# A change to a kernel

A Trainium2 kernel in Tile for eight cores. Each change is traced through the code before it is run; then its result is given, and at the end why.

## The reference

~~~python
import math
import jax, jax.numpy as jnp
from jax import lax
import numpy as np
D_MODEL = 1024
BATCH = 1
SEQ = 1024
DEPTH = 2
N_A_LAYERS = DEPTH // 2
N_B_LAYERS = DEPTH - N_A_LAYERS
CONV_WIDTH = 31
N_HEADS = 16
HEAD_DIM = D_MODEL // N_HEADS
D_FF = 4 * D_MODEL
D_PLE = 256
Q_BLOCK = 128
EPS = 1e-6
NEG_BIG = -1e30
kernel_name = "yoco_conformer_fox_hybrid"
def rmsnorm(x, g):
    xf = x.astype(jnp.float32)
    y = xf * lax.rsqrt(jnp.mean(xf * xf, axis=-1, keepdims=True) + EPS)
    return (y * g.astype(jnp.float32)).astype(x.dtype)
def layernorm(x, g, b):
    xf = x.astype(jnp.float32)
    mu = jnp.mean(xf, axis=-1, keepdims=True)
    xc = xf - mu
    var = jnp.mean(xc * xc, axis=-1, keepdims=True)
    y = xc * lax.rsqrt(var + EPS)
    return (y * g.astype(jnp.float32) + b.astype(jnp.float32)).astype(x.dtype)
def conformer_conv(hn, w_pw1, b_pw1, w_dw, b_dw, ln_g, ln_b, w_pw2, b_pw2):
    u = hn @ w_pw1 + b_pw1
    a, g = jnp.split(u, 2, axis=-1)
    u = a * jax.nn.sigmoid(g)
    kern = w_dw[:, None, :].astype(u.dtype)
    u = lax.conv_general_dilated(
        u, kern, window_strides=(1,), padding=((CONV_WIDTH - 1, 0),),
        dimension_numbers=("NWC", "WIO", "NWC"),
        feature_group_count=D_MODEL) + b_dw
    u = layernorm(u, ln_g, ln_b)
    u = jax.nn.silu(u)
    return u @ w_pw2 + b_pw2
def shared_kv(h, kv_norm, w_kvf, b_f):
    B, S, _ = h.shape
    u = rmsnorm(h, kv_norm) @ w_kvf
    k = u[..., :D_MODEL].reshape(B, S, N_HEADS, HEAD_DIM)
    v = u[..., D_MODEL:2 * D_MODEL].reshape(B, S, N_HEADS, HEAD_DIM)
    f_logit = (u[..., 2 * D_MODEL:] + b_f).astype(jnp.float32)
    log_f = jax.nn.log_sigmoid(f_logit)
    c = jnp.cumsum(log_f, axis=1)
    return k, v, jnp.transpose(c, (0, 2, 1))
def fox_attention(hn, w_q, w_o, k, v, c_bhs):
    B, S, _ = hn.shape
    nb = S // Q_BLOCK
    q = (hn @ w_q).reshape(B, S, N_HEADS, HEAD_DIM) * (HEAD_DIM ** -0.5)
    qb = jnp.transpose(q.reshape(B, nb, Q_BLOCK, N_HEADS, HEAD_DIM), (1, 0, 2, 3, 4))
    cb = jnp.transpose(c_bhs.reshape(B, N_HEADS, nb, Q_BLOCK), (2, 0, 1, 3))
    k_pos = jnp.arange(S)
    def one_block(args):
        q_blk, c_blk, i = args
        s = jnp.einsum("bqhd,bkhd->bhqk", q_blk, k,
                       preferred_element_type=jnp.float32)
        bias = c_blk[:, :, :, None] - c_bhs[:, :, None, :]
        q_pos = i * Q_BLOCK + jnp.arange(Q_BLOCK)
        causal = k_pos[None, :] <= q_pos[:, None]
        s = jnp.where(causal, s + bias, NEG_BIG)
        pr = jax.nn.softmax(s, axis=-1)
        return jnp.einsum("bhqk,bkhd->bqhd", pr.astype(v.dtype), v)
    o = lax.map(one_block, (qb, cb, jnp.arange(nb)))
    o = jnp.transpose(o, (1, 0, 2, 3, 4)).reshape(B, S, D_MODEL)
    return o @ w_o
def setup_float32(seed: int = 0) -> dict:
    key = jax.random.key(0)
    ks = jax.random.split(key, 32)
    f32 = jnp.float32
    nrm = lambda k, shape, scale: (jax.random.normal(k, shape, f32) * scale)
    gain = lambda k, shape: 1.0 + 0.05 * jax.random.normal(k, shape, f32)
    D = D_MODEL
    x = jax.random.normal(ks[0], (BATCH, SEQ, D), f32)
    p = jax.random.normal(ks[1], (DEPTH, BATCH, SEQ, D_PLE), f32)
    mix_norm = gain(ks[2], (DEPTH, D))
    conv_w_pw1 = nrm(ks[3], (N_A_LAYERS, D, 2 * D), D ** -0.5)
    conv_b_pw1 = nrm(ks[4], (N_A_LAYERS, 2 * D), 0.02)
    conv_w_dw = nrm(ks[5], (N_A_LAYERS, CONV_WIDTH, D), CONV_WIDTH ** -0.5)
    conv_b_dw = nrm(ks[6], (N_A_LAYERS, D), 0.02)
    conv_ln_g = gain(ks[7], (N_A_LAYERS, D))
    conv_ln_b = nrm(ks[8], (N_A_LAYERS, D), 0.02)
    conv_w_pw2 = nrm(ks[9], (N_A_LAYERS, D, D), 0.5 * D ** -0.5)
    conv_b_pw2 = nrm(ks[10], (N_A_LAYERS, D), 0.02)
    kv_norm = gain(ks[11], (D,))
    w_kvf = jnp.concatenate([
        nrm(ks[12], (D, 2 * D), D ** -0.5),
        nrm(ks[13], (D, N_HEADS), 0.1 * D ** -0.5),
    ], axis=1)
    b_f = jax.random.uniform(ks[14], (N_HEADS,), f32, 1.0, 6.0)
    attn_w_q = nrm(ks[15], (N_B_LAYERS, D, D), D ** -0.5)
    attn_w_o = nrm(ks[16], (N_B_LAYERS, D, D), 0.5 * D ** -0.5)
    ffn_norm = gain(ks[17], (DEPTH, D))
    ffn_w1 = nrm(ks[18], (DEPTH, D, D_FF), D ** -0.5)
    ffn_w2 = nrm(ks[19], (DEPTH, D_FF, D), 0.5 * D_FF ** -0.5)
    ple_norm = gain(ks[20], (DEPTH, D))
    ple_w_gate = nrm(ks[21], (DEPTH, D, D), D ** -0.5)
    ple_w_proj = nrm(ks[22], (DEPTH, D_PLE, D), 0.5 * D_PLE ** -0.5)
    final_norm = gain(ks[23], (D,))
    return {"x": x, "p": p, "mix_norm": mix_norm,
            "conv_w_pw1": conv_w_pw1, "conv_b_pw1": conv_b_pw1,
            "conv_w_dw": conv_w_dw, "conv_b_dw": conv_b_dw,
            "conv_ln_g": conv_ln_g, "conv_ln_b": conv_ln_b,
            "conv_w_pw2": conv_w_pw2, "conv_b_pw2": conv_b_pw2,
            "kv_norm": kv_norm, "w_kvf": w_kvf, "b_f": b_f,
            "attn_w_q": attn_w_q, "attn_w_o": attn_w_o,
            "ffn_norm": ffn_norm, "ffn_w1": ffn_w1, "ffn_w2": ffn_w2,
            "ple_norm": ple_norm, "ple_w_gate": ple_w_gate, "ple_w_proj": ple_w_proj,
            "final_norm": final_norm}
def reference_float32(x, p, mix_norm, conv_w_pw1, conv_b_pw1, conv_w_dw, conv_b_dw,
              conv_ln_g, conv_ln_b, conv_w_pw2, conv_b_pw2, kv_norm, w_kvf, b_f,
              attn_w_q, attn_w_o, ffn_norm, ffn_w1, ffn_w2, ple_norm, ple_w_gate,
              ple_w_proj, final_norm):
    h = x
    k = v = c_bhs = None
    for i in range(DEPTH):
        hn = rmsnorm(h, mix_norm[i])
        if i < N_A_LAYERS:
            h = h + conformer_conv(hn, conv_w_pw1[i], conv_b_pw1[i], conv_w_dw[i],
                                   conv_b_dw[i], conv_ln_g[i], conv_ln_b[i],
                                   conv_w_pw2[i], conv_b_pw2[i])
        else:
            j = i - N_A_LAYERS
            if j == 0:
                k, v, c_bhs = shared_kv(h, kv_norm, w_kvf, b_f)
            h = h + fox_attention(hn, attn_w_q[j], attn_w_o[j], k, v, c_bhs)
        hn = rmsnorm(h, ffn_norm[i])
        h = h + jnp.square(jax.nn.relu(hn @ ffn_w1[i])) @ ffn_w2[i]
        gate = jax.nn.sigmoid(rmsnorm(h, ple_norm[i]) @ ple_w_gate[i])
        h = h + gate * (p[i] @ ple_w_proj[i])
    return rmsnorm(h, final_norm)
_drawn_inputs = setup_float32
def setup_float32(seed=0):
    import zlib
    import numpy as np
    out = dict(_drawn_inputs(seed))
    spreads = {}
    factors = {'mix_norm': 3.218,
     'conv_b_pw1': 7.937,
     'conv_b_dw': 4.478,
     'conv_ln_g': 3.157,
     'conv_ln_b': 8.0,
     'conv_b_pw2': 2.761,
     'kv_norm': 6.634,
     'ple_norm': 8.0}
    for name, (base, spread) in spreads.items():
        noise = np.random.default_rng([zlib.crc32(name.encode()), seed]).standard_normal(out[name].shape)
        drawn = base * np.exp(spread * noise) if base else spread * noise
        out[name] = __import__('jax').numpy.asarray(drawn.astype(out[name].dtype))
    for name, factor in factors.items():
        out[name] = (out[name] * factor).astype(out[name].dtype)
    return out
def setup_inputs():
    return {k: jnp.asarray(v).astype(jnp.bfloat16) for k, v in setup_float32(0).items()}
def reference(**inputs):
    out = reference_float32(**{k: v.astype(jnp.float32) for k, v in inputs.items()})
    return jax.tree.map(lambda v: v.astype(jnp.bfloat16), out)
~~~

## The kernel

This version passes the check below. Parts that the changes do not touch are left out, as marked.

~~~python
import numpy as np
import ml_dtypes
import concourse.bass as bass
from concourse import mybir
from concourse.libnrt import PhysicalAddress, get_dma_mask_from_physical, logical_to_physical_core_id, TRN2_NUM_CORES_PER_NODE
dt = mybir.dt
BF = dt.bfloat16
FH = dt.float16
F32 = dt.float32
AF = mybir.ActivationFunctionType
ALU = mybir.AluOpType
AX = mybir.AxisListType
NODE = TRN2_NUM_CORES_PER_NODE
EPS = 1e-6
NEG = -1e30
R8 = ("core_a", "core_b", "hbm")
def input_shard_spec():
    return {
        "p": (None, None, R8, None),
        "ffn_w1": (None, None, "hbm"),
        "ffn_w2": (None, "hbm", None),
    }
def _mates(arm):
    first = arm.logical - arm.logical % 8
    return [logical_to_physical_core_id(first % NODE + r, arm.node_id_4, trn_type="TRN2") for r in range(8)]
def kernel(tc, ins, outs):
    nc = tc.nc
    out = outs[0]
    PE, V, A, P = nc.tensor, nc.vector, nc.scalar, nc.gpsimd
    bf = ml_dtypes.bfloat16
    eye = np.eye(128, dtype=np.float32)
    causal = np.where(np.arange(128)[None, :] <= np.arange(128)[:, None], 0.0, NEG).astype(np.float32)
    delta = np.tile(np.eye(32, dtype=np.float32), (4, 1))
    cst_np = np.concatenate([eye, causal, causal.T, delta], axis=1).astype(bf)
    cst_d = nc.inline_tensor(np.ascontiguousarray(cst_np), name="cst_bf")
    tri_np = 0.0625 * np.concatenate([np.triu(np.ones((128, 128), np.float32)), np.ones((128, 128), np.float32)], axis=1)
    tri_d = nc.inline_tensor(np.ascontiguousarray(tri_np.astype(np.float32)), name="cst_tri")
    NB = 9
    DEPTH = 3
    from contextlib import ExitStack
    with ExitStack() as es:
        sb = es.enter_context(tc.sbuf_pool(name="sb", bufs=1))
        wp = es.enter_context(tc.sbuf_pool(name="wp", bufs=NB))
        wk = es.enter_context(tc.sbuf_pool(name="wk", bufs=2))
        pools = {}
        def open_psum(name, bufs):
            pools["cm"] = tc.psum_pool(name=name, bufs=bufs, reuse_waits="tile")
            pools["p"] = pools["cm"].__enter__()
        def close_psum():
            pools["cm"].__exit__(None, None, None)
        open_psum("ps0", 8)
        es.enter_context(tc.manual_schedule())
        def bank(dtype=F32, tag="bank", bufs=None):
            kw = {} if bufs is None else {"bufs": bufs}
            return pools["p"].tile([128, 512 if dtype == F32 else 1024], dtype, name="bank", tag=tag, **kw)
        w3 = lambda ap: ap.rearrange("(k p) c -> p k c", p=128)
        chunks = []
        def add(key, shp, parts, gate=None):
            chunks.append((key, shp, parts, gate))
        def add_cols(key, ap, c0):
            v = w3(ap)[:, :, c0:c0 + 512]
            add(key, [128, 8, 512], [((slice(4 * i, 4 * i + 4), slice(None)), v[:, 4 * i:4 * i + 4, :]) for i in range(2)])
        def add_rows(key, ap, r0):
            v = ap[r0:r0 + 512, :].rearrange("(k p) c -> p k c", p=128)
            add(key, [128, 4, 1024], [((slice(2 * i, 2 * i + 2), slice(None)), v[:, 2 * i:2 * i + 2, :]) for i in range(2)])
        pw1 = w3(ins["conv_w_pw1"][0])
        for c in range(4):
            add(("pw1", c), [128, 8, 512], [((slice(None), slice(256 * i, 256 * i + 256)), pw1[:, :, 1024 * i + 256 * c:1024 * i + 256 * c + 256]) for i in range(2)])
        for c in range(2):
            add_cols(("p2", c), ins["conv_w_pw2"][0], 512 * c)
        def add_ffn(l):
            for c in range(4):
                add_cols(("w1", l, c), ins["ffn_w1"][l], 512 * c)
            v = ins["ple_w_proj"][l].rearrange("(k p) c -> p k c", p=128)
            add(("pj", l), [128, 2, 1024], [((slice(None), slice(None)), v)])
            for c in range(4):
                add_rows(("w2", l, c), ins["ffn_w2"][l], 512 * c)
            for c in range(2):
                add_cols(("wg", l, c), ins["ple_w_gate"][l], 512 * c)
        add_ffn(0)
        for nm in ("k", "q", "v"):
            for c in range(2):
                if nm == "q":
                    add_cols(("q", c), ins["attn_w_q"][0], 512 * c)
                else:
                    add_cols((nm, c), ins["w_kvf"], (0 if nm == "k" else 1024) + 512 * c)
        for c in range(2):
            add_cols(("wo", c), ins["attn_w_o"][0], 512 * c)
        add_ffn(1)
        order = [c[0] for c in chunks]
# ... lines 91 to 95 left out
        def dep(a, b):
            tc.add_manual_dep(a.ins, b.ins.name, mybir.DependencyInfo(mybir.DependencyClass.Sync, mybir.DependencyReason.DATA), reason="pace")
        def load_upto(n):
            while pos[0] < min(n, len(chunks)):
                key, shp, parts, _ = chunks[pos[0]]
                t = wp.tile(shp, BF, name="w", tag="w")
                for (ks, cs), src in parts:
                    d = nc.sync.dma_start(out=t[:, ks, cs], in_=src)
                    if len(issued) >= DEPTH:
                        dep(d, issued[-DEPTH])
# ... lines 106 to 112 left out
        LIMIT = [4]
        def W(key):
            load_upto(min(order.index(key) + NB, LIMIT[0]))
            return loaded[key]
        half = sb.tile([128, 1], F32, name="half")
        V.memset(half[:], -0.5)
        epst = sb.tile([128, 1], F32, name="epst")
        V.memset(epst[:], EPS)
        junk = sb.tile([128, 1024], BF, name="junk")
        def act_table(f):
            A.activation(junk[:, 0:1], half[:], f)
        act_table(AF.Sigmoid)
        wsrc = sb.tile([128, 512], BF, name="wsrc")
        V.memset(wsrc[:], 0.0)
        def warm(n):
            b = bank()
            for i in range(n):
                PE.matmul(b[:], lhsT=wsrc[:, 0:128], rhs=wsrc[:], start=True, stop=True)
        warm(3)
        x = sb.tile([128, 1024], BF, name="x")
        xh = sb.tile([32, 1024], BF, name="xh")
        pid = nc.sync.partition_id()
        nc.sync.dma_start(out=x[:], in_=ins["x"][0, bass.ds(pid * 128, 128), :])
        nc.sync.dma_start(out=xh[:], in_=ins["x"][0, bass.ds((pid + 7) % 8 * 128 + 96, 32), :])
        cst = sb.tile([128, 416], BF, name="cst")
        rows1 = sb.tile([32, 128], BF, name="rows1")
        rows2 = sb.tile([56, 128], BF, name="rows2")
        r2 = lambda ap: ap.rearrange("(a b) -> a b", b=128)
        r3 = lambda ap: ap.rearrange("l (a b) -> (l a) b", b=128)
        nc.sync.dma_start(out=cst[:], in_=cst_d[:])
        A.dma_start(out=rows1[0:16, :], in_=r3(ins["mix_norm"]))
        A.dma_start(out=rows1[16:32, :], in_=r2(ins["conv_b_pw1"][0]))
        wdw = sb.tile([31, 1024], BF, name="wdw")
        A.dma_start(out=wdw[:], in_=ins["conv_w_dw"][0])
        bdw = sb.tile([1, 1024], BF, name="bdw")
        bp2 = sb.tile([1, 1024], BF, name="bp2")
        ptok = sb.tile([128, 2, 256], BF, name="ptok")
        wf = sb.tile([128, 8, 16], BF, name="wf")
        bfb = sb.tile([128, 16], BF, name="bfb")
        tri = sb.tile([128, 256], F32, name="tri")
        fnb = sb.tile([128, 1024], BF, name="fnb")
        S_ = nc.sync.dma_start
        small += [
            lambda: None,
            lambda: S_(out=bdw[:], in_=ins["conv_b_dw"][0:1, :]),
            lambda: S_(out=rows2[0:8, :], in_=r2(ins["conv_ln_g"][0])),
            lambda: S_(out=rows2[8:16, :], in_=r2(ins["conv_ln_b"][0])),
            lambda: S_(out=rows2[24:40, :], in_=r3(ins["ffn_norm"])),
            lambda: S_(out=rows2[40:56, :], in_=r3(ins["ple_norm"])),
            lambda: (S_(out=rows2[16:24, :], in_=r2(ins["kv_norm"][:])), S_(out=bp2[:], in_=ins["conv_b_pw2"][0:1, :])),
            lambda: S_(out=ptok[:], in_=ins["p"][:, 0].rearrange("l t c -> t l c")),
            lambda: S_(out=wf[:], in_=w3(ins["w_kvf"])[:, :, 2048:2064]),
            lambda: S_(out=bfb[:], in_=ins["b_f"][:].partition_broadcast(128)),
            lambda: S_(out=tri[:], in_=tri_d[:]),
            lambda: S_(out=fnb[:], in_=ins["final_norm"][:].partition_broadcast(128)),
        ]
        ident = cst[:, 0:128]
        maskS = cst[:, 128:256]
        maskT = cst[:, 256:384]
        dl = cst[:, 384:416]
        identh = sb.tile([128, 128], FH, name="identh")
        onesf = tri[:, 128:256]
        load_upto(2)
        M = sb.tile([128, 32, 156], FH, name="M")
        V.memset(M[:, :, 155:156], 0.0)
        uT = sb.tile([128, 8, 160], FH, name="uT")
        kaug = [sb.tile([128, 1024], FH, name=f"kaug{i}") for i in range(2)]
        QA = sb.tile([128, 2, 1024], FH, name="QA")
        qaug = [QA[:, i, :] for i in range(2)]
        vaug = sb.tile([128, 8, 2, 65], FH, name="vaug")
        V.memset(vaug[:, :, :, 64:65], 1.0)
        X1 = sb.tile([128, 64 + 48], FH, name="X1")
        P.memset(X1[:], 0.0)
        X2 = sb.tile([128, 64 + 80], FH, name="X2")
        P.memset(X2[:], 16.0)
        onesr = sb.tile([1, 128], BF, name="onesr")
        P.memset(onesr[:], 1.0)
        fpad = sb.tile([128, 24], F32, name="fpad")
        V.memset(fpad[:, 0:8], 0.0)
        frecv = fpad[:, 8:24].rearrange("p (r n) -> p r n", n=2)
        fsc = [sb.tile([128, 24], F32, name=f"fsc{i}") for i in range(3)]
        for t in fsc:
            V.memset(t[:, 0:8], 0.0)
        orecv = sb.tile([128, 8, 128], FH, name="orecv")
        hTo = [sb.tile([128, 8, 128], FH, name=f"hTo{l}") for l in range(2)]
        prt = [sb.tile([128, 1024], BF, name=f"prt{l}") for l in range(2)]
        fin = sb.tile([128, 6, 1024], BF, name="fin")
        relay = sb.tile([128, 1024], BF, name="relay")
        h = sb.tile([128, 1024], FH, name="h")
        c1_ = sb.tile([128, 32], F32, name="c1_")
        c2_ = sb.tile([128, 56], F32, name="c2_")
# ... lines 204 to 207 left out
        def bcast(moves, recvs):
            s = sems.pop(0)
            tot = 0
            for (out_ap, in_ap, kw) in moves:
                tot += cc.remote_dma_broadcast_einops(out_ap, in_ap, remote_sem=s, **kw)
            return lambda: cc.wait_inc(s, tot, acquire=recvs)
        def pair(dst, src):
            s = sems.pop(0)
            for arm in tc.SwitchCoreId([mybir.EngineType.Pool], n=NODE):
                me = arm.logical % 8
                pa = PhysicalAddress.from_phys(_mates(arm)[me ^ 1])
                cc.remote_dma(dst, src, remote_sem=s, pid=pa.pnc, routing_id=pa.rid, dma_engine_mask=0xffff)
            return lambda: cc.wait_inc(s, 16, acquire=[dst])
        def p2p(me, ms_, to, dst, src, sem, n=None):
            m = get_dma_mask_from_physical(ms_[me], ms_[to])
            es_ = [e for e in range(16) if m >> e & 1][:n]
            pa = PhysicalAddress.from_phys(ms_[to])
            cc.remote_dma(dst, src, remote_sem=sem, pid=pa.pnc, routing_id=pa.rid, dma_engine_mask=sum(1 << e for e in es_))
        hmask = sb.tile([128, 1], F32, name="hmask")
        for arm in tc.SwitchCoreId([mybir.EngineType.Pool], n=NODE):
            P.memset(hmask[:], 0.0 if arm.logical % 8 == 0 else 1.0)
        def rstd_of(a, b, name):
            t = wk.tile([128, 1], F32, name="var", tag="var" + name)
            P.tensor_tensor(t[:], a, b, ALU.add)
            r = wk.tile([128, 1], F32, name="rstd", tag="rstd" + name)
            P.tensor_tensor(r[:], t[:], half[:], ALU.pow)
            return r
        def square(src, name, scale=1.0 / 32.0):
            ms = wk.tile([128, 1], F32, name="ms", tag="ms" + name)
            n = src.shape[-1]
            A.activation(junk[:, 0:n], src, AF.Square, scale=scale, accum_out=ms[:])
            return ms
        def mse(parts, eps, name):
            t = wk.tile([128, 1], F32, name="mse", tag="mse" + name)
            if len(parts) == 1:
                V.tensor_scalar(t[:], parts[0][:], eps, None, ALU.add)
            else:
                V.tensor_scalar(t[:], parts[0][:], parts[1][:], eps, ALU.add, ALU.add)
            return t
        def tblk(src, ks, dtype=FH):
            bs = []
            for par in range(2):
                b = bank(dtype)
                bs.append(b)
                for i, k in enumerate(ks[par::2]):
                    PE.transpose(b[:, 128 * i:128 * i + 128], src[:, 128 * k:128 * k + 128], identh[:] if dtype == FH else ident)
            return bs
        def evac(dst, src, g, on_act):
            if on_act:
                if g is None:
                    A.copy(dst, src)
                else:
                    A.activation(dst, src, AF.Copy, scale=g)
            else:
                if g is None:
                    V.tensor_copy(dst, src)
                else:
                    V.tensor_scalar(dst, src, g, None, ALU.mult)
        def tevac(bs, ks, pairs):
            for d, g in pairs:
                for i in range(len(ks) // 2):
                    for par in range(2):
                        k = ks[2 * i + par]
                        evac(d[:, k, :], bs[par][:, 128 * i:128 * i + 128], None if g is None else g[:, k:k + 1], par == 0)
        LO, HI, H4, H6 = range(0, 4), range(4, 8), range(4, 6), range(6, 8)
        tp = bank(BF)
        V.tensor_copy(identh[:], ident)
        PE.transpose(tp[:, 0:32], rows1[:], ident[0:32, 0:32])
        warm(4)
        ms = sb.tile([128, 2], F32, name="msx")
        V.memset(ms[:], 0.0)
        A.activation(junk[:], x[:], AF.Square, scale=1.0 / 32.0, accum_out=ms[:, 0:1])
        A.activation(junk[0:32, :], xh[:], AF.Square, scale=1.0 / 32.0, accum_out=ms[0:32, 1:2])
        half2 = sb.tile([128, 2], F32, name="half2")
        V.memset(half2[:], -0.5)
        rsx = sb.tile([128, 2], F32, name="rsx")
        P.tensor_scalar(ms[:], ms[:], EPS, None, ALU.add)
        P.tensor_tensor(rsx[:], ms[:], half2[:], ALU.pow)
        V.tensor_copy(c1_[:], tp[:, 0:32])
        mix = [c1_[:, 0:8], c1_[:, 8:16]]
        bpw1 = c1_[:, 16:32]
        xn = wk.tile([128, 1024], FH, name="hn", tag="hn", bufs=1)
        xnh = sb.tile([32, 1024], FH, name="xnh")
        xT = sb.tile([128, 8, 160], FH, name="xT")
        V.tensor_scalar(xn[:, 0:512], x[:, 0:512], rsx[:, 0:1], None, ALU.mult)
        V.tensor_scalar(xnh[:], xh[:], rsx[0:32, 1:2], None, ALU.mult)
        V.tensor_scalar(xn[:, 512:1024], x[:, 512:1024], rsx[:, 0:1], None, ALU.mult)
        wps = bank(BF)
        for k in range(8):
            PE.transpose(wps[:, 32 * k:32 * k + 31], wdw[:, 128 * k:128 * k + 128], ident[0:31, 0:31])
        for ks in (LO, HI):
            bs = [bank(FH), bank(FH)]
            for k in ks:
                o = 160 * (k % 4 // 2)
                PE.transpose(bs[k % 2][:, o:o + 32], xnh[:, 128 * k:128 * k + 128], identh[0:32, 0:32])
                PE.transpose(bs[k % 2][:, o + 32:o + 160], xn[:, 128 * k:128 * k + 128], identh[:])
            for k in ks:
                o = 160 * (k % 4 // 2)
                evac(xT[:, k, :], bs[k % 2][:, o:o + 160], mix[0][:, k:k + 1], k % 2 == 0)
        wT0 = sb.tile([128, 8, 32], BF, name="wT0")
        P.memset(wT0[:], 0.0)
        dlf = sb.tile([128, 32], F32, name="dlf")
        P.tensor_copy(dlf[:], dl)
        V.tensor_copy(wT0[:, :, 0:31], wps[:, 0:256].rearrange("p (k t) -> p k t", k=8)[:, :, 0:31])
        wT = sb.tile([128, 8, 4, 8], BF, name="wT")
        for j in range(4):
            for q in range(4):
                (V if q else P).tensor_copy(wT[32 * j:32 * j + 32, :, q, :], wT0[32 * q:32 * q + 32].rearrange("p k (m j) -> p k m j", j=4)[:, :, :, j])
        Sd = [wp.tile([128, 32, 128], BF, name="w", tag="w") for _ in range(2)]
        Sv = lambda q, m: Sd[q // 16][:, :, 8 * (q % 16) + m]
        wTf = wT[:].rearrange("p k q m -> p (k q m)")
        def stationary(qu):
            for c in range(32):
                o = Sd[qu // 2][:, c, 64 * (qu % 2):64 * (qu % 2) + 64]
                a = wTf[:, 64 * qu:64 * qu + 64]
                if c % 4 < 3:
                    V.tensor_scalar(o, a, dlf[:, c:c + 1], None, ALU.mult)
                else:
                    A.activation(o, a, AF.Copy, scale=dlf[:, c:c + 1])
        def expand(b0, b1, engines):
            V.tensor_scalar(uT[:, b0:b1, 0:32], uT[:, b0:b1, 0:32], hmask[:], None, ALU.mult)
            for i, (q, j) in enumerate((q, j) for q in range(4) for j in range(4)):
                n = 156 if j < 3 else 155
                o = M[32 * j:32 * j + 32, 4 * b0 + q:4 * b1:4, 0:n]
                a = uT[32 * q:32 * q + 32, b0:b1, j + 2:j + 2 + n]
                e = engines[i % len(engines)]
                (A.copy if e is A else e.tensor_copy)(o, a)
        cvb = []
        st6 = sb.tile([128, 4, 6], F32, name="st6")
        def conv(c):
            b = bank()
            cvb.append(b[:, 0:256])
            PE.matmul(b[:, 0:256], lhsT=onesr[:], rhs=bdw[:, 256 * c:256 * c + 256], start=True, stop=False, skip_group_check=True)
            for q in range(8 * c, 8 * c + 8):
                o = 32 * (q - 8 * c)
                for m in range(8):
                    PE.matmul(b[:, o:o + 32], lhsT=M[:, q, 4 * m:4 * m + 128], rhs=Sv(q, m), start=False, stop=(m == 7), skip_group_check=True)
            V.bn_stats(st6[:, c, :], b[:, 0:256])
        stationary(0)
        for c in range(4):
            w = W(("pw1", c))
            bs = [bank(), bank()]
            for o in (0, 1, 2, 3):
                for k in range(8):
                    PE.matmul(bs[o % 2][:, 160 * (o // 2):160 * (o // 2) + 160], lhsT=w[:, k, 128 * o:128 * o + 128], rhs=xT[:, k, :], start=(k == 0), stop=(k == 7))
            for u in range(2):
                j = 2 * c + u
                sg = wk.tile([128, 160], FH, name="sg", tag="sg")
                A.activation(sg[:], bs[u][:, 160:320], AF.Sigmoid, bias=bpw1[:, 8 + j:9 + j])
                V.scalar_tensor_tensor(uT[:, j, :], bs[u][:, 0:160], bpw1[:, j:j + 1], sg[:], ALU.add, ALU.mult)
                if c == 3:
                    expand(j, j + 1, [V, A, V, P])
            if c < 3:
                expand(2 * c, 2 * c + 2, [V, A, V, P, V])
                stationary(c + 1)
            if c > 0:
                conv(c - 1)
        conv(3)
        act_table(AF.Silu)
        LIMIT[0] = order.index(("wo", 0))
        W(("p2", 0))
        tp = bank(BF)
        PE.transpose(tp[:, 0:56], rows2[:], ident[0:56, 0:56])
        V.tensor_copy(c2_[:], tp[:, 0:56])
        gc = lambda r0: c2_[:, r0:r0 + 8]
        lng, lnb, kvn = gc(0), gc(8), gc(16)
        ffnn = [gc(24), gc(32)]
        plen = [gc(40), gc(48)]
        warm(8)
        mv = sb.tile([128, 2], F32, name="mv")
        V.bn_aggr(mv[:], st6[:])
        rs = rstd_of(mv[:, 1:2], epst[:], "ln")
        nmr = sb.tile([128, 1], F32, name="nmr")
        V.scalar_tensor_tensor(nmr[:], mv[:, 0:1], -1.0, rs[:], ALU.mult, ALU.mult)
        z = wk.tile([128, 1024], FH, name="hn", tag="hn", bufs=1)
        for i in range(4):
            o = z[:, 256 * i:256 * i + 256]
            if i % 2 == 0:
                V.tensor_scalar(o, cvb[i], mv[:, 0:1], rs[:], ALU.subtract, ALU.mult)
            else:
                A.activation(o, cvb[i], AF.Identity, scale=rs[:], bias=nmr[:])
        yT = wk.tile([128, 8, 128], FH, name="hT", tag="hT")
        for ks in (LO, HI):
            b = bank(FH)
            for i, k in enumerate(ks):
                PE.transpose(b[:, 128 * i:128 * i + 128], z[:, 128 * k:128 * k + 128], identh[:])
            for i, k in enumerate(ks):
                A.activation(yT[:, k, :], b[:, 128 * i:128 * i + 128], AF.Silu, scale=lng[:, k:k + 1], bias=lnb[:, k:k + 1])
        halves = [slice(0, 512), slice(512, 1024)]
        def mm_tok(c0, c1, lhs, wsf, mid=None, at=None, bias=None):
            b = bank()
            n, o, w = c0 // 512, c0 % 512, c1 - c0
            ws = wsf(n)
            if bias is not None:
                PE.matmul(b[:, 0:w], lhsT=onesr[:], rhs=bias[:, c0:c1], start=True, stop=False)
            for i, (l_, w_) in enumerate(zip(lhs, ws)):
                if mid is not None and i == at:
                    mid()
                PE.matmul(b[:, 0:w], lhsT=l_, rhs=w_[:, o:o + w], start=(i == 0 and bias is None), stop=(i == len(lhs) - 1))
            return b
        def linear_h(lhs, wsf, upd, gs, bias=None):
            hT = wk.tile([128, 8, 128], FH, name="hT", tag="hT")
            nk = len(lhs)
            piece = lambda ks: lambda: tevac(tblk(h, ks), ks, [(hT, gs)])
            upd(slice(0, 512), mm_tok(0, 512, lhs, wsf, bias=bias))
            upd(slice(512, 768), mm_tok(512, 768, lhs, wsf, piece(LO), nk - 1, bias=bias))
            upd(slice(768, 1024), mm_tok(768, 1024, lhs, wsf, piece(H4), nk - 2 if nk == 8 else nk - 4, bias=bias))
            piece(H6)()
            return hT
        def upd_add(res):
            def f(sl, b):
                for o in range(0, sl.stop - sl.start, 256):
                    c = slice(sl.start + o, sl.start + o + 256)
                    V.tensor_tensor(h[:, c], b[:, o:o + 256], res[:, c], ALU.add)
            return f
        hT = linear_h([yT[:, k, :] for k in range(8)], lambda n: [W(("p2", n))[:, k, :] for k in range(8)], upd_add(x), ffnn[0], bias=bp2)
        ppr = sb.tile([128, 2, 1024], FH, name="ppr")
        def proj_t(l):
            b = bank(BF)
            pT = wk.tile([128, 2, 128], BF, name="pT", tag="pT", bufs=1)
            for k in range(2):
                PE.transpose(b[:, 128 * k:128 * k + 128], ptok[:, l, 128 * k:128 * (k + 1)], ident)
            V.tensor_copy(pT[:].rearrange("p k t -> p (k t)"), b[:, 0:256])
            return pT
        def proj(l, pT):
            for n in range(2):
                b = bank()
                for k in range(2):
                    PE.matmul(b[:], lhsT=pT[:, k, :], rhs=W(("pj", l))[:, k, halves[n]], start=(k == 0), stop=(k == 1))
                V.tensor_scalar(ppr[:, l, halves[n]], b[:], 0.5, None, ALU.mult)
        def ffn(l, hT, gs2):
            arrive = pair(hTo[l][:], hT[:])
            ms = [square(h[:, halves[n]], f"f{n}") for n in range(2)]
            t = mse(ms, EPS, "f")
            r2_ = wk.tile([128, 1], F32, name="r2", tag="r2")
            if l == 0:
# ... lines 444 to 449 left out
            hid = [wk.tile([128, 16, 128], BF, name=f"hid{i}", tag=f"hid{i}", bufs=1) for i in range(2)]
            for who in range(2):
                src = hT if who == 0 else hTo[l]
                if who == 1:
                    pT = proj_t(l)
                    arrive()
                for c in range(4):
                    w = W(("w1", l, c))
                    b = bank()
                    if who == 0 and c == 0:
                        for kr in (LO, H4, H6):
                            for f in range(4):
                                for k in kr:
                                    PE.matmul(b[:, 128 * f:128 * f + 128], lhsT=w[:, k, 128 * f:128 * f + 128], rhs=src[:, k, :], start=(k == 0 and f == 0), stop=(k == 7 and f == 3), skip_group_check=True)
                    else:
                        for f in range(4):
                            for k in range(8):
                                PE.matmul(b[:, 128 * f:128 * f + 128], lhsT=w[:, k, 128 * f:128 * f + 128], rhs=src[:, k, :], start=(k == 0), stop=(k == 7))
                    rl = wk.tile([128, 512], F32, name="rl", tag="rl")
                    A.activation(rl[:], b[:], AF.Relu)
                    V.tensor_tensor(hid[who][:, 4 * c:4 * c + 4, :].rearrange("p f t -> p (f t)"), rl[:], b[:], ALU.mult)
            proj(l, pT)
            w2 = lambda n: [W(("w2", l, f // 4))[:, f % 4, halves[n]] for f in range(16)]
            psend = wk.tile([128, 1024], BF, name="psend", tag="psend", bufs=1)
            for n in range(2):
# ... lines 475 to 477 left out
            hp = wk.tile([128, 1024], F32, name="hp", tag="hp", bufs=1)
            first = [True]
            def upd(sl, b):
                if first[0]:
                    first[0] = False
                    arrive()
                    for q in range(2):
                        V.scalar_tensor_tensor(hp[:, halves[q]], prt[l][:, halves[q]], r2_[:], h[:, halves[q]], ALU.mult, ALU.add)
                for o in range(0, sl.stop - sl.start, 256):
                    c = slice(sl.start + o, sl.start + o + 256)
                    V.scalar_tensor_tensor(h[:, c], b[:, o:o + 256], r2_[:], hp[:, c], ALU.mult, ALU.add)
            gT = linear_h([hid[0][:, f, :] for f in range(16)], w2, upd, plen[l])
            ms = [square(h[:, halves[n]], f"g{n}", scale=1.0 / 16.0) for n in range(2)]
            V.tensor_scalar(ms[0][:], ms[0][:], 4 * EPS, None, ALU.add)
            rs = rstd_of(ms[1][:], ms[0][:], "g")
            hbase = wk.tile([128, 1024], FH, name="hn", tag="hn", bufs=1)
            for n in range(2):
                V.tensor_tensor(hbase[:, halves[n]], h[:, halves[n]], ppr[:, l, halves[n]], ALU.add)
            wg = lambda n: [W(("wg", l, n))[:, k, :] for k in range(8)]
            lhs = [gT[:, k, :] for k in range(8)]
            late = []
            for (c0, c1) in ((0, 512), (512, 768), (768, 1024)):
                b = mm_tok(c0, c1, lhs, wg)
                cs = [slice(c, c + 256) for c in range(c0, c1, 256)]
                sgs = []
                for q, sl in enumerate(cs):
                    sg = wk.tile([128, 256], FH, name="gsg", tag=f"gsg{q}")
                    A.activation(sg[:], b[:, 256 * q:256 * q + 256], AF.Tanh, scale=rs[:])
                    sgs.append(sg)
                for f in late:
                    f()
                for q, sl in enumerate(cs):
                    gp = wk.tile([128, 256], FH, name="gp", tag="gp")
                    V.tensor_tensor(gp[:], sgs[q][:], ppr[:, l, sl], ALU.mult)
                    V.tensor_tensor(h[:, sl], hbase[:, sl], gp[:], ALU.add)
                late = [lambda sl=sl: gs2(sl, sl.start // 256) for sl in cs]
            for f in late:
                f()
        msq = []
        ffn(0, hT, lambda sl, q: msq.append(square(h[:, sl], f"q{q}")))
        hk = sb.tile([128, 8, 128], FH, name="hk")
        hq = sb.tile([128, 8, 128], FH, name="hq")
        mq = sb.tile([128, 8], F32, name="mq")
        P.tensor_scalar(mq[:], mix[1], 0.125, None, ALU.mult)
        bl = []
        for ks in (LO, H4, H6):
            bl.append((tblk(h, ks), ks))
            tevac(*bl[-1], [(hk, kvn)])
            if ks != H6:
                warm(5)
        V.tensor_scalar(msq[0][:], msq[0][:], msq[1][:], EPS, ALU.add, ALU.add)
        V.tensor_tensor(msq[0][:], msq[0][:], msq[2][:], ALU.add)
        rs = rstd_of(msq[3][:], msq[0][:], "k")
        dgf = sb.tile([128, 128], F32, name="dgf")
        V.tensor_scalar(dgf[:], ident, rs[:], 16.0, ALU.mult, ALU.mult)
        b = bank()
        for k in range(8):
            PE.matmul(b[:, 0:16], lhsT=hk[:, k, :], rhs=wf[:, k, :], start=(k == 0), stop=(k == 7))
        bk = []
        for c in range(2):
            w = W(("k", c))
            b2 = bank()
            bk.append(b2)
            for j in range(4):
                for k in range(8):
                    PE.matmul(b2[:, 128 * j:128 * j + 128], lhsT=w[:, k, 128 * j:128 * j + 128], rhs=hk[:, k, :], start=(k == 0), stop=(k == 7))
                if c == 1 and j == 1:
                    brb = bank()
                    PE.matmul(brb[:, 0:128], lhsT=onesf, rhs=dgf[:], start=True, stop=True)
        for bb, ks in bl:
            tevac(bb, ks, [(hq, mq)])
        rbc = sb.tile([128, 128], F32, name="rbc")
        V.tensor_copy(rbc[:], brb[:, 0:128])
        fl = sb.tile([128, 16], F32, name="fl")
        V.scalar_tensor_tensor(fl[:], b[:, 0:16], rs[:], bfb[:], ALU.mult, ALU.add)
        fs = sb.tile([128, 16], F32, name="fs")
# ... lines 554 to 556 left out
        def feat_out(nm, banks, dst):
            snd = sb.tile([128, 8, 128], FH, name="snd" + nm)
            for c in range(2):
                V.tensor_tensor(snd[:, 4 * c:4 * c + 4, :], banks[c][:].rearrange("p (a t) -> p a t", a=4), rbc[:].unsqueeze(1).to_broadcast([128, 4, 128]), ALU.mult)
            return bcast([(dst[hd][0:64, :].rearrange("p (r t) -> p r t", r=8), snd[64 * hd:64 * hd + 64], dict(rearrange="R p S t -> S p R t")) for hd in range(2)], [dst[0][0:64, :], dst[1][0:64, :]])
# ... lines 562 to 580 left out
        c1 = sb.tile([128, 16], F32, name="c1")
        c2 = sb.tile([128, 16], F32, name="c2")
# ... lines 583 to 587 left out
        vs = sb.tile([128, 8, 128], FH, name="vs")
        def vproj(c, b, k0, k1):
            w = W(("v", c))
            for k in range(k0, k1):
                PE.matmul(b[:], lhsT=hk[:, k, :], rhs=w[:, k, :], start=(k == 0), stop=(k == 7))
            if k1 == 8:
                A.activation(vs[:, 4 * c:4 * c + 4, :].rearrange("p a t -> p (a t)"), b[:], AF.Copy, scale=rs[:])
# ... lines 595 to 607 left out
        osend = wk.tile([128, 8, 128], FH, name="sd", tag="sd", bufs=1)
        X2v = X2[:, 64:144].rearrange("p (a b) -> p a b", b=5)
        QB = list(range(7, -1, -1))
        nms = {}
        def smm(b, o, qb, hd, c0, n):
            last = c0 + n == 128 * (qb + 1)
            PE.matmul(b[:, o:o + n], lhsT=qaug[hd][:, 128 * qb:128 * qb + 128], rhs=kaug[hd][:, c0:c0 + n], start=True, stop=not last)
            if last:
                PE.matmul(b[:, o + n - 128:o + n], lhsT=ident, rhs=maskS, start=False, stop=True)
        def spass(n, hd):
            qb = QB[n]
            L = 128 * (qb + 1)
            if n not in nms:
                nms[n] = wk.tile([128, 2, 2], F32, name="nm", tag="nm", bufs=3)
# ... lines 622 to 635 left out
            mx = wk.tile([128, 2], F32, name="mx", tag="mx")
# ... lines 637 to 643 left out
        def mrow(n):
            b = bank(tag="m", bufs=1)
            for e in range(2):
                i = 2 * n + e
                PE.matmul(b[0:69, 128 * e:128 * e + 128], lhsT=X2[:, 5 * i:5 * i + 69], rhs=identh[:], start=True, stop=True)
            qb = QB[n]
            A.copy(QA[64:69, :, 128 * qb:128 * qb + 128], b[64:69, 0:256].rearrange("p (e t) -> p e t", e=2))
        pts = {}
        def tmm(b, o, qb, hd, kb):
            PE.matmul(b[:, o:o + 128], lhsT=kaug[hd][:, 128 * kb:128 * kb + 128], rhs=qaug[hd][:, 128 * qb:128 * qb + 128], start=True, stop=kb != qb)
            if kb == qb:
                PE.matmul(b[:, o:o + 128], lhsT=ident, rhs=maskT, start=False, stop=True)
        def tpass(n, hd):
            qb = QB[n]
            nk = qb + 1
            if n not in pts:
                pts[n] = wk.tile([128, 2, 8, 128], FH, name="pt", tag="pt")
# ... lines 661 to 674 left out
        def pvpass(n):
            qb = QB[n]
            b = bank(tag="o", bufs=1)
            for e in range(2):
                for kb in range(qb + 1):
                    PE.matmul(b[:, 65 * e:65 * e + 65], lhsT=pts[n][:, e, kb, :], rhs=vaug[:, kb, e, :], start=(kb == 0), stop=(kb == qb))
            bv_ = b[:, 0:130].rearrange("p (e d) -> p e d", e=2)
            rc = wk.tile([128, 2], F32, name="rc", tag="rc")
            V.reciprocal(rc[:], bv_[:, :, 64])
            V.tensor_tensor(osend[:, qb, :].rearrange("p (e d) -> p e d", e=2), bv_[:, :, 0:64], rc[:].unsqueeze(2).to_broadcast([128, 2, 64]), ALU.mult)
        parts = lambda n: [None] if QB[n] < 2 else [0, 1]
        sq_ = [(n, e) for n in range(8) for e in parts(n)]
        def S(k=1):
            for _ in range(k):
                if sq_:
                    spass(*sq_.pop(0))
# ... lines 691 to 721 left out
        oT = wk.tile([128, 8, 128], FH, name="hT", tag="hT")
# ... lines 723 to 726 left out
        y0 = sb.tile([128, 1024], FH, name="y0")
        y = sb.tile([128, 1024], BF, name="y")
        def fin1(sl, q):
            msf.append(square(h[:, sl], f"e{q}"))
            V.tensor_tensor(y0[:, sl], h[:, sl], fnb[:, sl], ALU.mult)
            if q == 2:
                V.tensor_scalar(msf[0][:], msf[0][:], msf[1][:], EPS, ALU.add, ALU.add)
                V.tensor_tensor(msf[0][:], msf[0][:], msf[2][:], ALU.add)
# ... lines 735 to 777 left out
~~~

## The check

Each version is built for the chip and then run in the instruction-level simulator with its race detector on. The run must end, and the outputs must be finite and agree with the reference within bounds. A version can fail by a data race, a semaphore race, a deadlock, NaN or inf, wrong values, a read of memory that it has not written, or a refusal by the build. The simulator fills memory that was never written with NaN and refuses most reads of bytes that still belong to an earlier tile. Tile gives a tile its slot at its first write; tiles of one tag take their slots in the order in which the code first writes them, while other ready work may be reordered; a deadlock over slots is found when the kernel is built. The race detector takes semaphore waits and drains, with what follows from them, as order. Queue order serves between TensorE's matmuls and transposes, except in the row-tile case below; on another engine it does not order a compute instruction's write after an earlier compute instruction's read, whatever the distance. It also counts as data races, when nothing orders them, two engines on one PSUM bank and 32-partition quadrant, reads included; two matmuls from different row tiles of one tiling mode into one bank and quadrant; and two Pool instructions in which different Q7 cores both read or both write the same 16 partitions, the cores being counted from each operand's start partition. A wait on an engine's compute instruction covers its earlier compute instructions. Most reads of SBUF or PSUM bytes last written under another tensor's name are refused, padding included.

## Change 1, to the kernel above

~~~diff
--- before.py
+++ after.py
@@ -31,7 +31,11 @@
     eye = np.eye(128, dtype=np.float32)
     causal = np.where(np.arange(128)[None, :] <= np.arange(128)[:, None], 0.0, NEG).astype(np.float32)
     delta = np.tile(np.eye(32, dtype=np.float32), (4, 1))
-    cst_np = np.concatenate([eye, causal, causal.T, delta], axis=1).astype(bf)
+    taps = np.zeros((128, 12), np.float32)
+    for t in range(31):
+        taps[t, t // 4] = 1.0
+        taps[t, 8 + t % 4] = 1.0
+    cst_np = np.concatenate([eye, causal, causal.T, delta, taps], axis=1).astype(bf)
     cst_d = nc.inline_tensor(np.ascontiguousarray(cst_np), name="cst_bf")
     tri_np = 0.0625 * np.concatenate([np.triu(np.ones((128, 128), np.float32)), np.ones((128, 128), np.float32)], axis=1)
     tri_d = nc.inline_tensor(np.ascontiguousarray(tri_np.astype(np.float32)), name="cst_tri")
@@ -119,6 +123,7 @@
         epst = sb.tile([128, 1], F32, name="epst")
         V.memset(epst[:], EPS)
         junk = sb.tile([128, 1024], BF, name="junk")
+        junkh = wk.tile([128, 1024], F32, name="hp", tag="hp", bufs=1)
         def act_table(f):
             A.activation(junk[:, 0:1], half[:], f)
         act_table(AF.Sigmoid)
@@ -131,19 +136,19 @@
         warm(3)
         x = sb.tile([128, 1024], BF, name="x")
         xh = sb.tile([32, 1024], BF, name="xh")
-        pid = nc.sync.partition_id()
-        nc.sync.dma_start(out=x[:], in_=ins["x"][0, bass.ds(pid * 128, 128), :])
-        nc.sync.dma_start(out=xh[:], in_=ins["x"][0, bass.ds((pid + 7) % 8 * 128 + 96, 32), :])
-        cst = sb.tile([128, 416], BF, name="cst")
+        cst = sb.tile([128, 428], BF, name="cst")
         rows1 = sb.tile([32, 128], BF, name="rows1")
         rows2 = sb.tile([56, 128], BF, name="rows2")
         r2 = lambda ap: ap.rearrange("(a b) -> a b", b=128)
         r3 = lambda ap: ap.rearrange("l (a b) -> (l a) b", b=128)
         nc.sync.dma_start(out=cst[:], in_=cst_d[:])
+        wdw = sb.tile([31, 1024], BF, name="wdw")
+        A.dma_start(out=wdw[:], in_=ins["conv_w_dw"][0])
         A.dma_start(out=rows1[0:16, :], in_=r3(ins["mix_norm"]))
         A.dma_start(out=rows1[16:32, :], in_=r2(ins["conv_b_pw1"][0]))
-        wdw = sb.tile([31, 1024], BF, name="wdw")
-        A.dma_start(out=wdw[:], in_=ins["conv_w_dw"][0])
+        pid = nc.sync.partition_id()
+        nc.sync.dma_start(out=x[:], in_=ins["x"][0, bass.ds(pid * 128, 128), :])
+        nc.sync.dma_start(out=xh[:], in_=ins["x"][0, bass.ds((pid + 7) % 8 * 128 + 96, 32), :])
         bdw = sb.tile([1, 1024], BF, name="bdw")
         bp2 = sb.tile([1, 1024], BF, name="bp2")
         ptok = sb.tile([128, 2, 256], BF, name="ptok")
@@ -155,6 +160,8 @@
         small += [
             lambda: None,
             lambda: S_(out=bdw[:], in_=ins["conv_b_dw"][0:1, :]),
+            lambda: None,
+            lambda: None,
             lambda: S_(out=rows2[0:8, :], in_=r2(ins["conv_ln_g"][0])),
             lambda: S_(out=rows2[8:16, :], in_=r2(ins["conv_ln_b"][0])),
             lambda: S_(out=rows2[24:40, :], in_=r3(ins["ffn_norm"])),
@@ -273,11 +280,16 @@
         tp = bank(BF)
         V.tensor_copy(identh[:], ident)
         PE.transpose(tp[:, 0:32], rows1[:], ident[0:32, 0:32])
-        warm(4)
+        warm(2)
+        mk = sb.tile([31, 4], F32, name="mk")
+        V.tensor_copy(mk[:], cst[0:31, 424:428])
+        wdj = wp.tile([128, 32, 4, 32], BF, name="w", tag="w")
+        for j, e in enumerate((V, V, P, V)):
+            e.tensor_scalar(wdj[0:31, :, j, :], wdw[:].rearrange("t (a c) -> t a c", c=32), mk[:, j:j + 1], None, ALU.mult)
         ms = sb.tile([128, 2], F32, name="msx")
         V.memset(ms[:], 0.0)
         A.activation(junk[:], x[:], AF.Square, scale=1.0 / 32.0, accum_out=ms[:, 0:1])
-        A.activation(junk[0:32, :], xh[:], AF.Square, scale=1.0 / 32.0, accum_out=ms[0:32, 1:2])
+        V.tensor_tensor_reduce(junkh[0:32, :], xh[:], xh[:], 1.0 / 1024.0, 0.0, ALU.mult, ALU.add, ms[0:32, 1:2])
         half2 = sb.tile([128, 2], F32, name="half2")
         V.memset(half2[:], -0.5)
         rsx = sb.tile([128, 2], F32, name="rsx")
@@ -292,9 +304,10 @@
         V.tensor_scalar(xn[:, 0:512], x[:, 0:512], rsx[:, 0:1], None, ALU.mult)
         V.tensor_scalar(xnh[:], xh[:], rsx[0:32, 1:2], None, ALU.mult)
         V.tensor_scalar(xn[:, 512:1024], x[:, 512:1024], rsx[:, 0:1], None, ALU.mult)
-        wps = bank(BF)
-        for k in range(8):
-            PE.transpose(wps[:, 32 * k:32 * k + 31], wdw[:, 128 * k:128 * k + 128], ident[0:31, 0:31])
+        wps = bank()
+        for a in range(32):
+            PE.matmul(wps[:, 8 * a:8 * a + 8], lhsT=wdj[0:31, a].rearrange("t j c -> t (j c)"), rhs=cst[0:31, 416:424], start=True, stop=True)
+        warm(4)
         for ks in (LO, HI):
             bs = [bank(FH), bank(FH)]
             for k in ks:
@@ -304,26 +317,19 @@
             for k in ks:
                 o = 160 * (k % 4 // 2)
                 evac(xT[:, k, :], bs[k % 2][:, o:o + 160], mix[0][:, k:k + 1], k % 2 == 0)
-        wT0 = sb.tile([128, 8, 32], BF, name="wT0")
-        P.memset(wT0[:], 0.0)
         dlf = sb.tile([128, 32], F32, name="dlf")
         P.tensor_copy(dlf[:], dl)
-        V.tensor_copy(wT0[:, :, 0:31], wps[:, 0:256].rearrange("p (k t) -> p k t", k=8)[:, :, 0:31])
-        wT = sb.tile([128, 8, 4, 8], BF, name="wT")
-        for j in range(4):
-            for q in range(4):
-                (V if q else P).tensor_copy(wT[32 * j:32 * j + 32, :, q, :], wT0[32 * q:32 * q + 32].rearrange("p k (m j) -> p k m j", j=4)[:, :, :, j])
+        wT = sb.tile([128, 256], BF, name="wT")
+        V.tensor_copy(wT[:], wps[:, 0:256])
         Sd = [wp.tile([128, 32, 128], BF, name="w", tag="w") for _ in range(2)]
         Sv = lambda q, m: Sd[q // 16][:, :, 8 * (q % 16) + m]
-        wTf = wT[:].rearrange("p k q m -> p (k q m)")
-        def stationary(qu):
-            for c in range(32):
-                o = Sd[qu // 2][:, c, 64 * (qu % 2):64 * (qu % 2) + 64]
-                a = wTf[:, 64 * qu:64 * qu + 64]
-                if c % 4 < 3:
-                    V.tensor_scalar(o, a, dlf[:, c:c + 1], None, ALU.mult)
-                else:
-                    A.activation(o, a, AF.Copy, scale=dlf[:, c:c + 1])
+        def stationary(hf):
+            a = wT[:, 128 * hf:128 * hf + 128]
+            for e, c0, c1 in ((V, 0, 14), (P, 14, 24)):
+                n = c1 - c0
+                e.tensor_tensor(Sd[hf][:, c0:c1, :], a.unsqueeze(1).to_broadcast([128, n, 128]), dl[:, c0:c1].unsqueeze(2).to_broadcast([128, n, 128]), ALU.mult)
+            for c in range(24, 32):
+                A.activation(Sd[hf][:, c, :], a, AF.Copy, scale=dlf[:, c:c + 1])
         def expand(b0, b1, engines):
             V.tensor_scalar(uT[:, b0:b1, 0:32], uT[:, b0:b1, 0:32], hmask[:], None, ALU.mult)
             for i, (q, j) in enumerate((q, j) for q in range(4) for j in range(4)):
@@ -344,6 +350,7 @@
                     PE.matmul(b[:, o:o + 32], lhsT=M[:, q, 4 * m:4 * m + 128], rhs=Sv(q, m), start=False, stop=(m == 7), skip_group_check=True)
             V.bn_stats(st6[:, c, :], b[:, 0:256])
         stationary(0)
+        stationary(1)
         for c in range(4):
             w = W(("pw1", c))
             bs = [bank(), bank()]
@@ -359,16 +366,15 @@
                     expand(j, j + 1, [V, A, V, P])
             if c < 3:
                 expand(2 * c, 2 * c + 2, [V, A, V, P, V])
-                stationary(c + 1)
             if c > 0:
                 conv(c - 1)
+        tp = bank(BF)
+        PE.transpose(tp[:, 0:56], rows2[:], ident[0:56, 0:56])
+        V.tensor_copy(c2_[:], tp[:, 0:56])
         conv(3)
         act_table(AF.Silu)
         LIMIT[0] = order.index(("wo", 0))
         W(("p2", 0))
-        tp = bank(BF)
-        PE.transpose(tp[:, 0:56], rows2[:], ident[0:56, 0:56])
-        V.tensor_copy(c2_[:], tp[:, 0:56])
         gc = lambda r0: c2_[:, r0:r0 + 8]
         lng, lnb, kvn = gc(0), gc(8), gc(16)
         ffnn = [gc(24), gc(32)]
~~~

### Trace

1. The diff, in order.
- Constants: `taps` adds 12 columns to `cst_np`; `cst` grows from 416 to 428 columns.
- `junkh`: a `wk` tile, tag `hp`, bufs=1, [128,1024] F32.
- The loads of `x`, `xh`, `cst`, `wdw` and `rows1` are reordered on the SP and ACT queues.
- `small` gets two `lambda: None` entries after the `bdw` entry.
- `warm(4)` becomes `warm(2)`; `mk` and `wdj` (one `wp` slot) are new; the sum of squares of `xh` moves to `V.tensor_tensor_reduce`.
- `wps` becomes an F32 bank filled by 32 matmuls, then `warm(4)`.
- `wT0` and the 16 copies go; `wT` is [128,256]; `stationary` works by half and uses V, P and A.
- `stationary(1)` moves ahead of the loop; `stationary(c + 1)` goes.
- The transpose of `rows2` and the copy to `c2_` move from after `W(("p2", 0))` to before `conv(3)`.

2. Is the tap layout right? `taps[t, t // 4]` fills columns 416 to 423 and `taps[t, 8 + t % 4]` columns 424 to 427. `mk = cst[0:31, 424:428]`, so `wdj[t, a, j, c]` is `wdw[t, 32a+c]` where t%4==j and 0 elsewhere. The matmul for a contracts 31 rows with `cst[0:31, 416:424]`, giving at partition 32j+c, column 8a+m, the single term `wdw[4m+j, 32a+c]`. The old value was `wT[32j+c, k, q, m] = wT0[32q+c, k, 4m+j]`, that is tap 4m+j of channel 128k+32q+c. With a=4k+q the columns agree: a=0 gives columns 0 to 7, a=13 (k=3, q=1) gives 104 to 111, a=31 gives 248 to 255. For j=3, m=7 the tap would be 31, which has no row, so the sum is 0, as the old memset gave. Each sum has one nonzero bf16 product, so rounding does no harm.

3. Do 32 groups with `start=True` in one bank harm each other? The Trainium skill's PSUM page says a first matmul clears the bits of its whole bank × quadrants, not the data. None of these groups accumulates after its one matmul, so the earlier columns stand. Both operands start at partition 0 and share one tile position. `wps[:, 0:256]` is written in full before `V.tensor_copy(wT[:], wps[:, 0:256])`.

4. `stationary(hf)`: hf=0 reads columns 0 to 127, hf=1 columns 128 to 255. c runs 0 to 13 on V, 14 to 23 on P, 24 to 31 on A: all 32 are covered once. `Sv(q, m)` reads `Sd[q // 16][:, :, 8 * (q % 16) + m]`: q=0 column 0 of half 0, q=17 column 8+m of half 1, q=31 column 120+m. These match column 8q+m of `wT`. Conv c=1 uses q 8 to 15, half 0; c=2 uses half 1. All operands are in SBUF, so Pool may take them, and the V inputs all start at partition 0.

5. `junkh` and `ms`. The only write to `junkh` is by the reduce, and nothing reads it. Its slot then passes to `hp` in `ffn`, a later first write of the same tag, size and dtype. `ms` column 1, rows 32 to 127, keeps the memset's zero. The sum of xh²/1024 matches Square at scale 1/32. The argument order of `tensor_tensor_reduce` is not shown.

6. Slots of `wp`, 9 in all. First writes: chunks 0 and 1 by `load_upto(2)`, `wdj`, two `Sd`, then chunks 2 and 3 by the first `W`, whose limit is min(0+9, 4)=4. That is 7. Afterwards `W(("p2", 0))` asks for min(4+9, 23)=13, chunks 4 to 12. Two fit at once; the other seven need the releases of chunks 0 and 1, `wdj`, both `Sd`, and chunks 2 and 3. All of those are last read at or before `conv(3)`, which stands earlier in the code and needs none of the new chunks. No cycle appears here. `wdj` is 32·4·32·2 = 8192 bytes per partition, the size of the largest other `w` tiles.

7. Who writes `rows2` before the moved `PE.transpose(tp[:, 0:56], rows2[:], ident[0:56, 0:56])`? Its only printed writers are five DMAs in `small`: rows 0:8, 8:16, 24:40, 40:56, and 16:24 with `bp2`. In the new list, counting from 0, these are entries 4, 5, 6, 7 and 8; entries 0 to 3 are None, `bdw`, None, None. `small` is drained somewhere in `load_upto`, whose tail is left out.

8. How many entries can have been drained at that read? `LIMIT = [4]` stands until `LIMIT[0] = order.index(("wo", 0))`, which now follows the transpose. The calls before it are `load_upto(2)` and `W(("pw1", c))` for c = 0 to 3. Each of the four asks for at most 4 chunks: c=0 loads chunks 2 and 3, and c=1 to 3 find `pos[0] < 4` false.
   At one entry per chunk, four entries are gone, 0 to 3, and no byte of `rows2` has been written. At one entry per DMA (each pw1 chunk has two parts), eight are gone, 0 to 7, and rows 16:24 are still unwritten, since entry 8 is the ninth. The first entry being a placeholder fits a paced, one-per-chunk drain.

9. Would the old order have covered it? There the transpose followed `W(("p2", 0))`, which loads nine more chunks, 4 to 12. With four entries gone, nine more pops would reach every `rows2` entry: the old list held them at 2 to 6. The new list holds them at 4 to 8, likewise reachable, but only after the call that now comes later. So the block removed from below `W(("p2", 0))` was relying on that call for its writers.

10. Could the scheduler hold the transpose for the later DMA? The order of a read and a write follows code order: the later DMA is a write after this read, so it waits for the transpose and not the reverse. In the one-per-chunk case the read finds a tile with no first write at all, hence no slot. In the per-DMA case it reads 8 never-written rows, which the transpose carries into `c2_[:, 16:24]`.

11. The remaining places. `bdw` is still entry 1, drained under either pacing by the first loads, before `conv(0)`. `cst` is loaded before `identh`, `mk` and the taps are read; `wdw` is loaded before `wdj`. The moved `tp` takes one of eight banks while three `cvb` banks are held, and the other earlier banks have their last use ahead of `conv(3)`.

12. Weighing. The arithmetic of the tap rewrite, the slots and the banks hold. The fault met first is the transpose of `rows2` ahead of its loads. It does not depend on the schedule, only on the drain rate in the unseen tail, and both plausible rates leave rows unwritten. The forecast is a refused read of memory that was never written, at the build or in the simulator.

Verdict before the run: it reads memory that it has not written, or goes out of bounds (chance of passing: 7 in 100).

### Result

The version produced NaN or inf.

~~~text
concourse.bass_interp.WorkerFailure: Worker process crashed during simulation: 1 (exit code 1), 2 (exit code 1), 3 (exit code 1), 4 (exit code 1), 5 (exit code 1), 6 (exit code 1), 7 (exit code 1), 8 (exit code 1)
Worker 1 raised bass_rust.NonfiniteError: bank_893 has 1024 nan elements, 14.285714285714285%
(The other workers' errors are in this exception's `raised`, and on stderr.)
~~~

## Trying a fix

Step 8 found it, in its one-entry-per-DMA case. The transpose writes 128 × 56 = 7168 elements; 1024, or 14.2857 percent, are 128 × 8: `rows2[16:24]`, entry 8. The repair puts that load in entry 7, keeping the early transpose and both placeholders.

~~~diff
--- before.py
+++ after.py
@@ -166,6 +166,6 @@
             lambda: S_(out=rows2[8:16, :], in_=r2(ins["conv_ln_b"][0])),
             lambda: S_(out=rows2[24:40, :], in_=r3(ins["ffn_norm"])),
-            lambda: S_(out=rows2[40:56, :], in_=r3(ins["ple_norm"])),
-            lambda: (S_(out=rows2[16:24, :], in_=r2(ins["kv_norm"][:])), S_(out=bp2[:], in_=ins["conv_b_pw2"][0:1, :])),
+            lambda: (S_(out=rows2[40:56, :], in_=r3(ins["ple_norm"])), S_(out=rows2[16:24, :], in_=r2(ins["kv_norm"][:]))),
+            lambda: S_(out=bp2[:], in_=ins["conv_b_pw2"][0:1, :]),
             lambda: S_(out=ptok[:], in_=ins["p"][:, 0].rearrange("l t c -> t l c")),
             lambda: S_(out=wf[:], in_=w3(ins["w_kvf"])[:, :, 2048:2064]),
~~~

Exactly eight unwritten rows indicate that entry 7 has run and entry 8 has not, so all 56 rows should now be loaded before the transpose. The list keeps its length, and `bp2` is still loaded by the later `W(("p2", 0))`, ahead of its matmul. No tile or bank is added. The remaining risk is a fault after the transpose that the NaN hid, such as the argument order of `tensor_tensor_reduce` giving wrong values; the odds favour a pass. Chance of passing: 86 in 100.

The patched version passed the check.

The run confirms that `rows2[16:24]` in entry 7 is loaded before the transpose; the patched version was not run on a chip. It cures the fault and keeps the early transpose and both placeholders. It gives up one load's place: `kv_norm` is issued one entry earlier. The try states the one-entry-per-DMA rate plainly, though the drain is left out: the message shows only that eight rows were unwritten, the order of the list and the pass point to rows 16:24, and the rate is likely. No other printed place needs mending.

## Why change 1 failed

The deciding rule is the check's: never-written memory holds NaN, and a load that the code issues after a read does not serve that read.

Before the change, `kv_norm` stood at entry 6, inside the eight entries that the four pw1 chunks likely drain, and the transpose also followed `W(("p2", 0))`. The two added `lambda: None` and the move together took away both protections.

On a chip there would be harm too: the printed code scales `hk` by `kvn = gc(16)`, which would hold whatever bytes were in SBUF. Not run there.

The trace in hindsight. The cause was reached, but the form was not: step 12's "a refused read of memory that was never written" is false; the read was allowed and the simulator stopped on NaN in the transpose's bank. Steps 8 and 10 decided it, in their per-DMA case.

Step 8's guess "fits a paced, one-per-chunk drain" rested on the left-out tail and is false: four entries would leave all 56 rows unwritten, while 48 were written. Step 9's "was relying on that call for its writers" is false: eight drained entries already covered the old entries 2 to 6.

The pass fits eight entries drained before the read, and shows that the tap rewrite, the slots and the banks hold under the check.

To carry over. When a read is moved ahead of a call that also issues paced loads, or entries are inserted into the paced list, count the entries drained before the read and compare with the index of the last load that writes its operand.
